# A change to a kernel

A Trainium2 kernel in raw Bass. Each change is traced through the code before it is run; then its result is given, and at the end why.

## The inputs

From the reference program:

~~~python
D_MODEL = 1024
BATCH = 1
SEQ = 256
DEPTH = 2
CHUNK = 64
N_A_LAYERS = DEPTH // 2
N_B_LAYERS = DEPTH - N_A_LAYERS
SSM_EXPAND = 2
D_INNER = SSM_EXPAND * D_MODEL
SSM_HEAD_DIM = 64
SSM_HEADS = D_INNER // SSM_HEAD_DIM
SSM_GROUPS = 8
SSM_HEADS_PER_GROUP = SSM_HEADS // SSM_GROUPS
D_STATE = 128
D_CONV = 4
CONV_DIM = D_INNER + 2 * SSM_GROUPS * D_STATE
D_IN_PROJ = 2 * D_INNER + 2 * SSM_GROUPS * D_STATE + SSM_HEADS
DT_MIN = 1e-3
DT_MAX = 1e-1
SB_HEADS = 16
SB_HEAD_DIM = D_MODEL // SB_HEADS
SB_WIDTH = SB_HEADS * SB_HEAD_DIM
Q_BLOCK = 128
D_FF = 4 * D_MODEL
DEEPNORM_ALPHA = (2 * DEPTH) ** 0.25
DEEPNORM_BETA = (8 * DEPTH) ** -0.25
LN_EPS = 1e-5
RMS_EPS = 1e-5
DEPTH_2 = 1
H_A = 8
HD_A = 64
W_A = H_A * HD_A
MOBA_BLOCK = 256
MOBA_TOPK = 3
Q_CHUNK = 64
NUM_BUCKETS = 32
MAX_EXACT = NUM_BUCKETS // 2
MAX_DISTANCE = 128
H_B = 4
HD_B = 128
W_B = H_B * HD_B
CONV_K = 4
DN_CHUNK = 64
N_GROUPS = 4
EXPERTS_PER_GROUP = 8
TOPK_IN_GROUP = 2
D_FF_EXPERT = 256
def setup_inputs(seed=0):
    out = dict(first_inputs(seed))
    for name, value in second_inputs(seed + 1).items():
        if name != "x":
            out[name + "_2"] = value
    return out
def setup_inputs(seed=0):
    import zlib
    import numpy as np
    out = dict(_drawn_inputs(seed))
    spreads = {}
    factors = {'ssm_conv_b': 3.473,
     'rel_bias_2': 3.225,
     'final_norm_w_2': 7.716,
     'norm1_w_2': 8.0,
     'norm2_w_2': 5.204,
     'b_mod_2': 3.135,
     'onorm_w_2': 8.0,
     'b_rg_2': 8.0,
     'b_re_2': 45.626}
    for name, (base, spread) in spreads.items():
        noise = np.random.default_rng([zlib.crc32(name.encode()), seed]).standard_normal(out[name].shape)
        drawn = base * np.exp(spread * noise) if base else spread * noise
        out[name] = jnp.asarray(drawn.astype(out[name].dtype))
    for name, factor in factors.items():
        out[name] = (out[name] * factor).astype(out[name].dtype)
    return out
~~~

## The kernel

This version passes the check below. Parts that the changes do not touch are left out, as marked.

~~~python
from contextlib import ExitStack
import concourse.bass as bass
from concourse import mybir
F32 = mybir.dt.float32
F32R = mybir.dt.float32r
ACT = mybir.ActivationFunctionType
ALU = mybir.AluOpType
AX_X = mybir.AxisListType.X
P = 128
T = 256
TT = T // P
D = 1024
# ... lines 13 to 15 left out
RMS_EPS = 1e-5
# ... lines 17 to 19 left out
XT_TILES = D_INNER // P
GROUPS = 8
# ... lines 22 to 39 left out
CONST = {}
# ... lines 41 to 45 left out
CONST_W = _n
COLS = {}
# ... lines 48 to 52 left out
ROWS = {}
# ... lines 54 to 111 left out
def wait(eng, sem, value):
    if isinstance(value, int) and value <= 0:
        return
    eng.wait_ge(sem, value)
# ... lines 116 to 122 left out
def build(nc, x, weights, small, consts, levels, onehot, cols, rows, ln_rows, rms_rows, b_mod, rel_bias, out):
    with ExitStack() as ctx:
        def mem(name, kib, shape, dt=F32):
            return nc.alloc_sbuf_tensor_at(name, shape, dt, offset=16512 + int(kib * 1024))
# ... lines 127 to 129 left out
        PS = ctx.enter_context(nc.psum_tensor("banks", [P, 8, 512], F32))
# ... lines 131 to 138 left out
        const = mem("const", 120, [P, CONST_W])
# ... lines 140 to 143 left out
        ident = const[:, slice(*CONST["ident"])]
        anti = const[:, slice(*CONST["anti"])]
        triu_ones = const[:, slice(*CONST["triu_ones"])]
        triu, ones = triu_ones[:, 0:128], triu_ones[:, 128:256]
        mask_neg = const[:, slice(*CONST["mask_neg"])]
        later = const[:, slice(*CONST["later"])]
        before = const[:, slice(*CONST["before"])]
        rank = const[:, slice(*CONST["rank"])]
        cc = {n: col[:, a:b] for n, (a, b) in COLS.items()}
        rr = {n: row[:, a:b] for n, (a, b) in ROWS.items()}
# ... lines 154 to 156 left out
        mhalf = tiny[:, 34:42]
# ... lines 158 to 161 left out
        dt_all = mem("dt", 202.25, [P, 64])[:, :]
        da_all = mem("da", 202.5, [P, 64])[:, :]
# ... lines 164 to 166 left out
        wsh = small_hi[:, :].rearrange("p (k n) -> p k n", k=KD)
        wsl = small_lo[:, :].rearrange("p (k n) -> p k n", k=KD)
        xbcT = mem("xbcT", 136, [P, 32, T])
        zT = mem("zT", 168, [P, XT_TILES, T])
# ... lines 171 to 179 stand in the diff
        ysq = mem("y_sq", 102, [P, 2, T])
        ysk = [mem(f"y_skip{b}", 200 + b, [P, T]) for b in range(2)]
        dt_rows = mem("dt_rows", 200, [32, T])
        rbuf = [mem(f"relu{b}", 160 + 2 * b, [P, 512]) for b in range(2)]
# ... lines 184 to 219 left out
        yrs = mx
# ... lines 221 to 270 left out
        S = Signals()
# ... lines 272 to 278 left out
        def _(sp):
            sp.dma_start(const[:, 0:P], consts[:, 0:P]).then_inc(S["x_in0"], 16)
            sp.dma_start(h[:, 0, :], x[0:P, :]).then_inc(S["x_in0"], 16)
            sp.dma_start(h[:, 1, :], x[P:T, :]).then_inc(S["x_in1"], 16)
            for u, (name, n) in enumerate(ORDER):
# ... lines 284 to 286 left out
                if u == 1:
                    sp.dma_start(const[:, P:], consts[:, P:]).then_inc(S["const_in"], 16)
                    sp.dma_start(col[:, :], cols).then_inc(S["const_in"], 16)
                if u == 3:
                    sp.dma_start(small_raw[:, :], small).then_inc(S["const_in"], 16)
                    sp.dma_start(row[:, :], rows.to_broadcast([P, ROWS_W])).then_inc(S["const_in"], 16)
# ... lines 293 to 300 left out
        def _(act):
            A = act.activation
            step = Steps(act, S["act_step"])
            def split(u):
# ... lines 305 to 307 left out
                A(hi[u % RING][:, :], raw[u % RING][:, :], ACT.Copy).then_inc(S["w_hi_done"], 1)
            def tr_high(r, n, bank):
                act.wait_ge(S["tr_done"], 4 * r + n + 1)
                A(hTh[:, 4 * (n % 2):4 * (n % 2) + 4, n // 2 * P:(n // 2 + 1) * P], tr_bank(n, bank), ACT.Copy
# ... lines 312 to 318 left out
            def softplus(n, ready, before=0):
                act.wait_ge(S[ready[0]], ready[1])
                step(A(st[:, 0:n], sx[:, 0:n], ACT.Abs))
                A(st[:, 0:n], st[:, 0:n], ACT.Exp, scale=-1.0).then_inc(S[ready[2]], 1)
                act.wait_ge(S[ready[2]], before + 1)
                A(sw[:, 0:n], st[:, 0:n], ACT.Ln, bias=1.0).then_inc(S[ready[2]], 1)
            to_T(0)
            act.wait_ge(raw_ready[0], 16)
            for c in range(2):
                A(unit_half(hi[0], c), unit_half(raw[0], c), ACT.Copy).then_inc(S[("first_hi", "w_hi_done")[c]], 1)
            for j in range(1, AHEAD):
# ... lines 330 to 336 stand in the diff
                for c in range(2):
                    ct = 2 * n + c
                    A(acc[n % 2][:, c, :], PS[:, n % 4, c * T:(c + 1) * T], ACT.Identity,
                      bias=cc["conv_b"][:, ct:ct + 1], scale=cc["conv_w"][:, 4 * ct + 3:4 * ct + 4]
# ... lines 341 to 343 left out
                A(xbcT[:, 2 * n:2 * n + 2, :], acc[n % 2][:, :, :], ACT.Silu).then_inc(S["silu_done"], 1)
                if n == DT_AFTER:
                    act.wait_ge(S["narrow_mm"], 1)
                    A(dt_rows[:, :], PS[0:32, 4, 0:T], ACT.Copy).then_inc(S["narrow_sb"], 1)
                if n == DT_AFTER + 2:
                    act.preload_act_table_set("natural_log_exp_and_others")
                    step(A(rr["a_log"], rr["a_log"], ACT.Exp))
                    softplus(64, ("dt_read", 1, "dt_exp"))
            def z_read(n):
                act.wait_ge(S["unit_done"], at("in", 16 + n) + 1)
                A(zT[:, 2 * n:2 * n + 2, :], PS[:, (1, 7)[n % 2], :].rearrange("p (c t) -> p c t", c=2), ACT.Silu
# ... lines 355 to 366 stand in the diff
                    A(yTh[:, c, g, :], zT[:, 2 * g + c, :], ACT.Copy).then_inc(S["yhi"], 1)
            def decay(hp):
                g = hp // 2
                if hp % 2 == 0:
                    act.wait_ge(S["cb_mm"], g + 1)
                    wait(act, S["m_ready"], 2 * g - 2)
# ... lines 373 to 386 stand in the diff
                    y_square((hp - 3) // 2)
                if hp % 2 == 0 and hp >= 6:
# ... lines 389 to 396 stand in the diff
                for n in range(first, first + count):
                    split(at(name, n) + AHEAD)
            def relu(m, e):
# ... lines 400 to 404 left out
            def rows_high(m, t):
                act.wait_ge(S["rows_tr"], 2 * m + t + 1)
                for e in range(2):
                    last = A(aTh[e][:, :, t * P:(t + 1) * P], tr_bank(0, 2 + t)[:, 2 * e:2 * e + 2, :], ACT.Copy)
                last.then_inc(S["act_hi"], 1)
            def mlp(m):
                name = f"mlp{m}"
                def high(e):
                    act.wait_ge(S["sq2_done"], CHUNKS * m + e + 1)
                    act.wait_ge(S["unit_done"], mlp_down_at(m, e - 2) + 1)
                    A(aTh[e % 2][:, :, :], sbuf[e % 2][:, :].rearrange("p (c t) -> p c t", c=2), ACT.Copy
# ... lines 416 to 447 left out
            def v_part(c):
                act.wait_ge(S["unit_done"], at("v", 2 * c + 1) + 1)
                for t in range(TT):
                    A(V[:, t, 512 * c:512 * c + 512], PS[:, 4 + 2 * c + t, :], ACT.Copy).then_inc(S["v_read"], 1)
# ... lines 452 to 454 left out
            def kq_read(i, bank):
                act.wait_ge(S["unit_done"], kq_at(i) + 1)
                dst, scale = ((kT, 1.0), (qT, 0.125))[i % 2]
                A(dst[:, i // 2 * 2:i // 2 * 2 + 2, :], PS[:, bank, :].rearrange("p (c t) -> p c t", c=2),
                  ACT.Copy, scale=scale).then_inc(S["kq_read"], 1)
# ... lines 460 to 462 left out
            def o_high(p):
                act.wait_ge(S["att_values"], p + 1)
                A(oTh[:, p, :], PS[:, 4, 0:T], ACT.Copy).then_inc(S["att_oT_hi"], 1)
            def soft(p):
                a = abuf[p % 2][:, :, :]
                act.wait_ge(S["att_scores"], p + 1)
                wait(act, S["att_top"], p - 1)
# ... lines 470 to 473 left out
                A(a, a, ACT.Ln, bias=1.0).then_inc(S["att_read"], 1)
            def weights_of(p):
                act.wait_ge(S["att_normed"], p + 1)
                A(wbuf[p % 2][:, :, :], wbuf[p % 2][:, :, :], ACT.Exp).then_inc(S["att_weight"], 1)
# ... lines 478 to 516 left out
            for t in range(TT):
                A(va[:, t, :], PS[:, 4 + t, :], ACT.Copy).then_inc(S["v_read"], 1)
# ... lines 519 to 525 left out
            A(bg_rows[:, :], PS[0:8, 4, 0:T], ACT.Copy).then_inc(S["narrow_sb"], 1)
            act.wait_ge(S["small_read"], 2 + 1)
# ... lines 528 to 531 left out
            for n in range(4):
# ... lines 533 to 535 left out
                if n < 2:
                    A(qaT[:, 2 * n:2 * n + 2, :], x, ACT.Copy, scale=0.125).then_inc(S["qk_read"], 1)
                else:
                    A(kaT[:, 2 * n - 4:2 * n - 2, :], x[:, :, ::-1], ACT.Copy).then_inc(S["qk_read"], 1)
# ... lines 540 to 559 left out
            def probT(n):
                act.wait_ge(S["att_second"], SB_PAIRS + n + 1)
                wait(act, S["att_values"], SB_PAIRS + n - 1)
                A(pTb[n % 2][:, :], PS[:, 2 + n % 2, 0:384], ACT.Copy).then_inc(S["att_read"], 1)
            def ya_high(p):
                act.wait_ge(S["att_values"], SB_PAIRS + 2 * p + 2)
                A(yaTh[:, p, :], PS[:, 4 + p % 2, 0:T], ACT.Copy).then_inc(S["att_oT_hi"], 1)
            def s_exp(n):
                act.wait_ge(S["att_top"], SB_PAIRS + n + 1)
                wait(act, S["att_second"], SB_PAIRS + n - 1)
# ... lines 570 to 589 left out
            for i, n in enumerate(L2_ORDER):
                act.wait_ge(S["l2_bc"], i + 1)
                last = A(rn[:, 2 * n:2 * n + 2, :], PS[:, n, :].rearrange("p (c t) -> p c t", c=2), ACT.Ln,
                         bias=l2r[:, 0:1])
            step(last)
            for n in L2_ORDER:
                A(rn[:, 2 * n:2 * n + 2, :], rn[:, 2 * n:2 * n + 2, :], ACT.Exp, scale=-0.5).then_inc(S["l2_rstd"], 1)
            act.wait_ge(S["small_read"], 4 + 1)
            A(ecum, ncum, ACT.Exp, scale=-1.0).then_inc(S["small_act"], 1)
            for t in range(TT):
                act.wait_ge(S["dec_arg"], t + 1)
                d = LT[:, 4 * t:4 * t + 4, :]
                A(d, d, ACT.Exp).then_inc(S["dec_exp"], 1)
            gate_sigmoid(0)
            for t in range(TT):
                act.wait_ge(S["n_tr"], t + 1)
                A(NT[:, 4 * t:4 * t + 4, :], tr_bank(0, 2 + t), ACT.Copy).then_inc(S["n_read"], 1)
            gate_sigmoid(1)
            for m in range(1, 7):
                for t in range(TT):
# ... lines 610 to 612 left out
                    A(Ub[:, 4 * t:4 * t + 4, :], tr_bank(0, t), ACT.Copy).then_inc(S["u_read"], 1)
                    if m >= 2:
                        act.wait_ge(S["xt_tr"], 2 * (m - 1) + t - 1)
                        A(XiT[:, 4 * t:4 * t + 4, :], tr_bank(0, 4 + t), ACT.Copy).then_inc(S["xt_copied"], 1)
                split(at("gate", m - 1) + AHEAD)
            for n, dst, b in ((1, vn0, 2), (2, S1, 3), (3, R, 2)):
                act.wait_ge(S["vn_mm"], n)
                A(dst[:, :, :], tr_bank(0, b), ACT.Copy).then_inc(S["vn_sb"], 1)
            act.wait_ge(S["o_mm"], 1)
            A(ob[:, 0, :], PS[:, 4, :], ACT.Copy).then_inc(S["o_part"], 1)
            gate_sigmoid(2)
            act.wait_ge(S["o_mm"], 2)
            A(ob[:, 1, :], PS[:, 5, :], ACT.Copy).then_inc(S["o_part"], 1)
# ... lines 626 to 628 left out
            for t in range(TT):
                act.wait_ge(S["yb_tr"], t + 1)
                A(ybTh[:, :, t * P:(t + 1) * P], tr_bank(0, 4 + t), ACT.Copy).then_inc(S["yb_hi"], 1)
# ... lines 632 to 650 left out
            A(rsc[:, 10:12], rsc[:, 10:12], ACT.Exp).then_inc(S["small_act"], 1)
# ... lines 652 to 654 left out
            def group_high(g, half, bank=7):
                act.wait_ge(S["tr_done"], 28 + 2 * g + half + 1)
                A(hgh[g % 2][:, 4 * half:4 * half + 4, :], tr_bank(0, bank), ACT.Copy).then_inc(S["tr_hi"], 1)
            def moe(nt):
# ... lines 659 to 662 left out
                def y_high(g):
                    for c in range(2):
                        act.wait_ge(S["yg_sb"], 2 * g + c + 1)
                        A(ygh[:, 512 * c:512 * c + 512], yg[:, 512 * c:512 * c + 512], ACT.Copy).then_inc(S["yg_hi"], 1)
# ... lines 667 to 695 left out
            act.wait_ge(S["small_read"], 6 + 1)
# ... lines 697 to 708 left out
        def _(pe):
# ... lines 710 to 781 left out
            def small_columns(b, rows, n):
                for t in range(TT):
                    last = pe.transpose(PS[:, b, T + 64 * t:T + 64 * t + n], rows[:, t * P:(t + 1) * P],
                                        ident[0:n, 0:n])
# ... lines 786 to 794 left out
            for n in range(16):
                wait(pe, S["conv_done"], n - 3)
# ... lines 797 to 800 left out
                if n == DT_AFTER + 1:
                    pe.wait_ge(S["narrow_sb"], 1)
                    small_columns(4, dt_rows, 32).then_inc(S["small_mm"], 1)
            da = da_all.rearrange("p (t n) -> p t n", t=TT)
            pe.wait_ge(S["da_done"], 1)
# ... lines 806 to 813 stand in the diff
                for c in range(4):
                    last = pe.transpose(tr_bank(n, X_BANKS[n % 4])[:, c, :], xbcT[:, k + c, t * P:(t + 1) * P], ident)
                last.then_inc(S["xtr_done"], 1)
# ... lines 817 to 827 left out
            pe.wait_ge(S["small_read"], 2)
            pe.wait_ge(S["x_read"], 8)
            def scores(g):
                wait(pe, S["cb_read"], g)
                b, c = xbcT[:, 16 + g, :], xbcT[:, 24 + g, :]
                mm(PS[:, 0, 0:256], b[:, 0:P], c, start=True, stop=True)
                mm(PS[:, 0, 256:384], b[:, P:T], c[:, P:T], start=True, stop=True).then_inc(S["cb_mm"], 1)
# ... lines 835 to 843 stand in the diff
                wait(pe, S["y_read"], hp - 1)
                for c in range(2):
                    o, n, m = PS[64 * c:64 * c + 64, 4 + hp % 2, 0:T], 2 * hp + c, dec[hp % 3][:, c, :]
                    mm(o, X[:, 0, 64 * n:64 * n + 64], m[:, 0:T], start=True, stop=False)
                    last = mm(o[:, P:T], X[:, 1, 64 * n:64 * n + 64], m[:, T:T + P], start=False, stop=True)
# ... lines 849 to 866 stand in the diff
                return tile_N(at("out", n), t, yT, 4 * (n % 4), 4, [[PS[:, b, :] for b in OUT_BANKS[n // 4]]],
                              n % 4 == 0, n % 4 == 3)
            def out_unit(n):
# ... lines 870 to 881 left out
            for hp in range(PAIRS):
# ... lines 883 to 886 left out
                if hp < 12:
                    z_half(2 + hp // 2, hp % 2)
                head_y(hp)
                if hp >= 12:
# ... lines 891 to 906 stand in the diff
            def mod_sum(i, bank, parts=range(4)):
                for c in parts:
                    mm(PS[:, bank + c, :], ones, mod[:, 2 * i + c // 2, 512 * (c % 2):512 * (c % 2) + 512], start=True,
                       stop=True).then_inc(S["mod_sum"], 1)
            def mlp(m, r, between):
# ... lines 912 to 919 left out
                def rows_to_T(t):
                    pe.wait_ge(S["sq2_done"], CHUNKS * m + t + 1)
                    for c in range(4):
                        last = pe.transpose(tr_bank(0, 2 + t)[:, c, :], sbuf[t][:, c * P:(c + 1) * P], ident)
# ... lines 924 to 949 left out
                wait(pe, S["mod_read"], 8 * m)
# ... lines 951 to 976 left out
            def sb_scores(p):
                wait(pe, S["sb_zl"], p - 1)
# ... lines 979 to 989 left out
            def sb_sums(p):
                pe.wait_ge(S["att_top"], p + 1)
                wait(pe, S["att_normed"], p)
# ... lines 993 to 998 left out
            def sb_values(p):
                pe.wait_ge(S["att_weight"], p + 1)
                wait(pe, S["att_oT_lo"], p)
# ... lines 1002 to 1063 left out
            mm(PS[0:H_A, 0, 0:TABLE_W], relb[:, :], tabs[:, 0:TABLE_W], start=True, stop=True
               ).then_inc(S["small_mm"], 1)
# ... lines 1066 to 1072 left out
            for n in range(4):
                unit_T(at(("qa", "ka")[n // 2], n % 2), hT, [PS[:, n, c * T:(c + 1) * T] for c in range(2)])
                if n == 0:
                    pe.wait_ge(S["narrow_sb"], 2)
                    small_columns(4, bg_rows, 8).then_inc(S["small_mm"], 1)
# ... lines 1078 to 1094 left out
            def s_scores(n):
                p, r = n // 2, slice(64 * (n % 2), 64 * (n % 2) + 64)
                wait(pe, S["att_top"], SB_PAIRS + n - 1)
# ... lines 1098 to 1100 left out
            def s_probT(n):
                pe.wait_ge(S["att_normed"], SB_PAIRS + n + 1)
                wait(pe, S["att_read"], SB_PAIRS + n - 1)
# ... lines 1104 to 1106 left out
            def s_values(n):
                p = n // 2
                pe.wait_ge(S["att_read"], SB_PAIRS + n + 1)
                wait(pe, S["att_oT_lo"], SB_PAIRS + p - 1)
# ... lines 1111 to 1114 left out
            pe.wait_ge(S["small_read"], 2 + 1)
# ... lines 1116 to 1132 left out
            pe.wait_ge(S["da_done"], 2)
            for t in range(TT):
                last = mm(PS[:, 0, 4 * t:4 * t + 4], triu, gdec[:, 4 * t:4 * t + 4], start=True, stop=True)
            last.then_inc(S["small_mm"], 1)
# ... lines 1137 to 1143 left out
            for t in range(TT):
                for n in range(H_B):
                    last = mm(PS[:, 4 + t, n * P:(n + 1) * P], gdec[:, 4 * t + n:4 * t + n + 1].to_broadcast([P, P]),
                              triu, start=True, stop=True)
                last.then_inc(S["gb_mm"], 1)
            pe.wait_ge(S["small_read"], 4 + 1)
# ... lines 1150 to 1191 left out
            for m in range(1, 7):
                for t in range(TT):
# ... lines 1194 to 1196 left out
                    if m >= 2:
                        wait(pe, S["xt_copied"], 2 * (m - 2) + t - 1)
# ... lines 1199 to 1201 left out
                for t in range(TT):
                    pe.wait_ge(S["u_read"], 2 * m + t - 1)
                    wait(pe, S["xt_copied"], 2 * (m - 1) + t - 1)
# ... lines 1205 to 1268 left out
            logits(1).then_inc(S["small_mm"], 1)
# ... lines 1270 to 1277 left out
            mm(PS[:, 2, 8:12], ones, oh[:, 1, :], start=False, stop=True).then_inc(S["small_mm"], 1)
# ... lines 1279 to 1288 left out
            def moe(nt):
# ... lines 1290 to 1331 left out
                def scatter_half(g, t):
                    wait(pe, S["sc_read"], 2 * g + t)
# ... lines 1334 to 1344 left out
                if nt == 1:
# ... lines 1346 to 1350 left out
                    last.then_inc(S["small_mm"], 1)
# ... lines 1352 to 1357 left out
                for e in range(EXPERTS + 1):
# ... lines 1359 to 1361 left out
                    if 1 <= e < EXPERTS:
                        wait(pe, S["gu_done"], gated_by(e - 2 if nt == 1 else e - 1, nt))
# ... lines 1364 to 1373 left out
                    if e >= 1:
                        before_g, last_n = divmod(e - 1, 8)
                        if nt == 1 and last_n == 0:
                            wait(pe, S["yg_sb"], 2 * before_g)
# ... lines 1378 to 1383 left out
            pe.wait_ge(S["small_read"], 6 + 1)
# ... lines 1385 to 1390 left out
        def _(dve):
            tt, ts, stt = dve.tensor_tensor, dve.tensor_scalar, dve.scalar_tensor_tensor
# ... lines 1393 to 1399 left out
            def tr_low(r, n, bank):
                dve.wait_ge(S["tr_hi"], 4 * r + n + 1)
                a = (slice(None), slice(4 * (n % 2), 4 * (n % 2) + 4), slice(n // 2 * P, (n // 2 + 1) * P))
                tt(hTl[a], tr_bank(n, bank), hTh[a].bitcast(F32), ALU.subtract).then_inc(S["tr_lo"], 1)
# ... lines 1404 to 1409 left out
            def softplus(out, n, s, before=0):
                dve.wait_ge(s, before + 1)
                step(ts(su[:, 0:n], st[:, 0:n], 1.0, None, ALU.add))
                step(ts(sv[:, 0:n], su[:, 0:n], -1.0, None, ALU.add))
                step(tt(sv[:, 0:n], st[:, 0:n], sv[:, 0:n], ALU.subtract))
# ... lines 1415 to 1417 left out
                step(tt(sv[:, 0:n], sv[:, 0:n], sw[:, 0:n], ALU.add))
                step(stt(out, sx[:, 0:n], 0.0, sv[:, 0:n], ALU.max, ALU.add))
            to_T(0)
            for c in range(2):
                dve.wait_ge(S[("first_hi", "w_hi_done")[c]], 1)
                tt(unit_half(lo[0], c), unit_half(raw[0], c), unit_half(hi[0], c).bitcast(F32), ALU.subtract
# ... lines 1424 to 1426 left out
            dve.wait_ge(S["small_hi_done"], 2)
            tt(small_lo[:, :], small_raw[:, :], small_hi[:, :].bitcast(F32), ALU.subtract
               ).then_inc(S["small_lo_done"], 1)
            for n in range(16):
                dve.wait_ge(S["conv_first"], 2 * n + 2)
                for c in range(2):
                    for b in range(1, 4):
                        k = 4 * (2 * n + c) + 3 - b
                        a = acc[n % 2][:, c, b:T]
                        last = stt(a, PS[:, n % 4, c * T:(c + 1) * T - b], cc["conv_w"][:, k:k + 1], a, ALU.mult,
                                   ALU.add)
                        if not (c == 1 and b == 3):
                            step(last)
# ... lines 1440 to 1448 stand in the diff
                    dve.wait_ge(S["small_mm"], 1)
                    tt(sx.rearrange("p (t n) -> p t n", t=TT),
                       PS[:, 4, T:T + 128].rearrange("p (t n) -> p t n", t=TT)[:, :, 0:32],
                       rr["dt_bias"].rearrange("p (o n) -> p o n", o=1).to_broadcast([P, TT, 32]), ALU.add
                       ).then_inc(S["dt_read"], 1)
# ... lines 1454 to 1460 stand in the diff
                tt(X[:, t, k * P:(k + 4) * P].rearrange("p (n d) -> p n d", d=64),
                   PS[:, X_BANKS[n % 4], :].rearrange("p (n d) -> p n d", d=64),
                   dt_all[:, 32 * t + 2 * k:32 * t + 2 * k + 8].rearrange("p (n o) -> p n o", o=1
                                                                         ).to_broadcast([P, 8, 64]),
# ... lines 1465 to 1467 left out
            def decay_arg(hp):
                dve.wait_ge(S["csb_done"], hp + 1)
                wait(dve, S["y_done"], hp - 2)
                for c in range(2):
                    n, o = 2 * hp + c, PS[:, 2 + hp % 2, c * T:(c + 1) * T]
                    stt(dec[hp % 3][:, c, 0:T], o, ncs[:, n:n + 1], mask_neg, ALU.add, ALU.add)
                    last = stt(dec[hp % 3][:, c, T:T + P], o[:, P:T], ncs[:, 32 + n:33 + n], mask_neg[:, 0:P],
                               ALU.add, ALU.add)
                last.then_inc(S["d_read"], 1)
            def skip(hp):
                dve.wait_ge(S["y_done"], hp + 1)
# ... lines 1479 to 1493 stand in the diff
                    dve.wait_ge(S["yhi"], 2 * g + c + 1)
                    tt(yTl[:, 2 * g + c, :], zT[:, 2 * g + c, :], yTh[:, c, g, :].bitcast(F32), ALU.subtract
                       ).then_inc(S["ylo"], 1)
# ... lines 1497 to 1499 left out
            for hp in range(PAIRS):
# ... lines 1501 to 1503 left out
                if hp == 0:
                    split(at("in", 17) + AHEAD)
                if hp % 2 == 1 and hp < 12:
# ... lines 1507 to 1523 stand in the diff
            split(at("out") + 3 + AHEAD)
            def plain_splits(name, count, first=0):
                for n in range(first, first + count):
# ... lines 1527 to 1529 left out
            def ln_sum(r, t, last_unit, banks, parts=(0, 1)):
# ... lines 1531 to 1533 left out
                for c, s in halves()[parts[0]:parts[-1] + 1]:
                    b = (OUT_BANKS if r == 0 else O_BANKS)[c][t] if r in (0, 2) else banks + 2 * c + t
                    last = stt(pre[:, t, s], h[:, t, s], ALPHA, PS[:, b, :], ALU.mult, ALU.add)
                step(last)
            def ln_stats(t):
# ... lines 1539 to 1542 left out
                ts(veps[:, t:t + 1], mv[:, t, 1:2], LN_EPS, None, ALU.add).then_inc(S["ln_var"], 1)
            def ln_gain(r, t):
                dve.wait_ge(S["row_in"], 16 * r + 16)
                step(stt(pre[:, t, :], pre[:, t, :], mv[:, t, 0:1], ln_row[:, 0, :], ALU.subtract, ALU.mult))
            def ln_bias(r, t):
                dve.wait_ge(S["ln_rstd"], TT * r + t + 1 if r < 3 else 6 + 2 * t + 1)
                for c, s in halves():
                    stt(h[:, t, s], pre[:, t, s], rstd[:, t:t + 1], ln_row[:, 1, s], ALU.mult, ALU.add
# ... lines 1551 to 1578 left out
            def mlp(m, mods):
                name = f"mlp{m}"
                def low(e):
                    dve.wait_ge(S["act_hi"], CHUNKS * m + e + 1)
                    tt(aTl[e % 2][:, :, :], sbuf[e % 2][:, :].rearrange("p (c t) -> p c t", c=2),
                       aTh[e % 2][:, :, :].bitcast(F32), ALU.subtract).then_inc(S["act_lo"], 1)
# ... lines 1585 to 1623 left out
            dve.tensor_copy(ident_r[:, :], ident).then_inc(S["sb_const"], 1)
            ts(past_r[:, :], before, -1.0, -NEG, ALU.add, ALU.mult).then_inc(S["sb_const"], 1)
# ... lines 1626 to 1633 left out
            def negative(p):
                dve.wait_ge(S["att_read"], p + 1)
                wait(dve, S["att_second"], p - 1)
                stt(nbuf[p % 2][:, :, :], scores_of(p), 0.0, abuf[p % 2][:, :, :], ALU.max, ALU.add
                    ).then_inc(S["att_top"], 1)
            def positive(p):
                dve.wait_ge(S["att_top"], p + 1)
                wait(dve, S["att_values"], p - 1)
                tt(wbuf[p % 2][:, :, :], scores_of(p), nbuf[p % 2][:, :, :], ALU.subtract).then_inc(S["sb_zl"], 1)
            def normed(p):
# ... lines 1644 to 1646 left out
                tt(w, w, PS[:, 6:8, 0:384], ALU.subtract).then_inc(S["att_normed"], 1)
# ... lines 1648 to 1673 left out
            def rms_mean(r, t):
                dve.wait_ge(S["rms_sq"], TT * r + t + 1)
                ts(veps[:, t:t + 1], ms8[:, t:t + 1], 1.0 / D, EPS2, ALU.mult, ALU.add).then_inc(S["ln_var"], 1)
# ... lines 1677 to 1702 left out
            dve.wait_ge(S["small_mm"], 2 + 1)
# ... lines 1704 to 1708 left out
            dve.wait_ge(S["small_mm"], 3 + 1)
            dve.tensor_copy(bg, PS[:, 4, T:T + 128].rearrange("p (t n) -> p t n", t=TT)[:, :, 0:8]
                            ).then_inc(S["small_read"], 1)
            dve.wait_ge(S["small_read"], 2 + 1)
            tt(sx[:, 0:8].rearrange("p (t n) -> p t n", t=TT), bg[:, :, 4:8],
               rr["dt_bias2"].rearrange("p (o n) -> p o n", o=1).to_broadcast([P, TT, 4]), ALU.add
               ).then_inc(S["small_read"], 1)
            softplus(gdec, 8, S["dt_exp"], 2)
            stt(gdec.rearrange("p (t n) -> p t n", t=TT), gdec.rearrange("p (t n) -> p t n", t=TT), -1.0,
                rr["a_log2"].rearrange("p (o n) -> p o n", o=1).to_broadcast([P, TT, 4]), ALU.mult, ALU.mult
                ).then_inc(S["da_done"], 1)
# ... lines 1720 to 1733 left out
            def s_max(n):
                dve.wait_ge(S["att_scores"], SB_PAIRS + n + 1)
                wait(dve, S["att_weight"], SB_PAIRS + 2 * n - 2)
# ... lines 1737 to 1740 left out
                ts(nmx[:, 2 * n:2 * n + 2], mx[:, 2 * n:2 * n + 2], -1.0, None, ALU.mult).then_inc(S["att_top"], 1)
# ... lines 1742 to 1771 left out
            dve.wait_ge(S["small_mm"], 4 + 1)
            ts(ncum, PS[:, 0, 0:8], -1.0, None, ALU.mult).then_inc(S["small_read"], 1)
            dve.wait_ge(S["small_read"], 4 + 1)
# ... lines 1775 to 1817 left out
            for t in range(TT):
# ... lines 1819 to 1821 left out
                tt(XiT[:, b, :], wide(ident), XiT[:, b, :], ALU.subtract).then_inc(S["x_upd"], 1)
            for m in range(1, 7):
                for t in range(TT):
# ... lines 1825 to 1827 left out
                    tt(x[:, b, :], x[:, b, :], tr_bank(0, bank), ALU.subtract).then_inc(S["x_upd"], 1)
# ... lines 1829 to 1844 left out
            ts(rs8, rs8, 1.0 / P, EPS2, ALU.mult, ALU.add).then_inc(S["o_stat"], 1)
# ... lines 1846 to 1863 left out
            def mix(t):
# ... lines 1865 to 1868 left out
                for c, s in halves():
                    tt(mm_a[:, t, s], mm_a[:, t, s], gate_b[:, t, s], ALU.add).then_inc(S["h_half"], 1)
# ... lines 1871 to 1876 left out
            def residual(t):
# ... lines 1878 to 1882 left out
                tt(h[:, t, :], h[:, t, :], pre[:, t, :], ALU.add).then_inc(S["res_done"], 1)
# ... lines 1884 to 1903 left out
            dve.wait_ge(S["small_mm"], 5 + 1)
            tt(lg[:, :, :], PS[:, 0, 0:128].rearrange("p (t n) -> p t n", t=TT)[:, :, 0:36],
               rr["b_route"].rearrange("p (o n) -> p o n", o=1).to_broadcast([P, TT, 36]), ALU.add
               ).then_inc(S["small_read"], 1)
            dve.wait_ge(S["small_read"], 5 + 1)
            step(dve.reduce_max(rsc[:, 0:2], lg[:, :, 0:4], axis=AX_X))
            ts(rsc[:, 2:4], rsc[:, 0:2], -1.0, None, ALU.mult).then_inc(S["rt_max"], 1)
# ... lines 1911 to 1922 left out
            tt(rsc[:, 10:12], rsc[:, 10:12], rsc[:, 8:10], ALU.subtract).then_inc(S["rt_max"], 1)
# ... lines 1924 to 1936 left out
            dve.wait_ge(S["small_mm"], 6 + 1)
            step(dve.tensor_copy(place[:, 0:12], PS[:, 2, 0:12]))
            step(dve.reduce_max(place[:, 12:13], place[:, 8:12], axis=AX_X))
            dve.tensor_copy(most[:, :], place[:, 12:13]).then_inc(S["small_read"], 1)
# ... lines 1941 to 1949 left out
            dve.wait_ge(S["small_read"], 6 + 1)
            def moe(nt):
                def low(e):
                    dve.wait_ge(S["act_hi"], 32 + e + 1)
                    tt(eTl[e % 2][:, :, 0:nt * P], PS[:, 2, 0:2 * nt * P].rearrange("p (c t) -> p c t", c=2),
                       eTh[e % 2][:, :, 0:nt * P].bitcast(F32), ALU.subtract).then_inc(S["act_lo"], 1)
# ... lines 1956 to 1981 left out
                def y_low(g):
                    for c, s in halves():
                        dve.wait_ge(S["yg_hi"], 2 * g + c + 1)
                        tt(ygl[:, s], yg[:, s], ygh[:, s].bitcast(F32), ALU.subtract).then_inc(S["yg_lo"], 1)
                def add_half(g, t):
                    dve.wait_ge(S["sc_mm"], 2 * g + t + 1)
                    a = h[:, t, :].rearrange("p (c n) -> p c n", c=2)
                    tt(a, a, PS[:, 5:7, :], ALU.add).then_inc(S["sc_read"], 1)
                if nt == 1:
# ... lines 1991 to 1996 left out
                    dve.wait_ge(S["small_mm"], 7 + 1)
# ... lines 1998 to 2021 left out
                if nt == 1:
                    last_y()
                    y_low(3)
                    for c, s in halves():
                        for t in range(TT):
                            dve.wait_ge(S["sc_last"], 2 * c + t + 1)
                            tt(h[:, t, s], h[:, t, s], PS[:, LAST_BANKS[t][c], :], ALU.add).then_inc(S["moe_done"], 1)
                else:
# ... lines 2030 to 2033 left out
                    for c, s in halves():
                        for t in range(TT):
                            tt(h[:, t, s], h[:, t, s], pre[:, t, s], ALU.add).then_inc(S["moe_done"], 1)
# ... lines 2037 to 2041 left out
            for t in range(TT):
                dve.wait_ge(S["rms_sq"], 2 * TT + TT + t + 1)
                tt(ms8[:, 2 * t:2 * t + 1], ms8[:, 2 * t:2 * t + 1], ms8[:, 2 * t + 1:2 * t + 2], ALU.add
                   ).then_inc(S["ms_sum"], 1)
                dve.wait_ge(S["ms_sum"], t + 1)
                ts(veps[:, t:t + 1], ms8[:, 2 * t:2 * t + 1], 1.0 / D, EPS2, ALU.mult, ALU.add).then_inc(S["ln_var"], 1)
            for t in range(TT):
                dve.wait_ge(S["ln_rstd"], 12 + t + 1)
                dve.wait_ge(S["final_in"], 16)
                for s in [slice(0, D)] if t == 0 else [slice(0, 512), slice(512, D)]:
                    stt(fin[:, t, s], h[:, t, s], rstd[:, t:t + 1], final_row[:, s], ALU.mult, ALU.mult
# ... lines 2053 to 2058 stand in the diff
            def gated(hp):
# ... lines 2060 to 2069 stand in the diff
                d = dec[hp % 3][:, :, :]
                pool.tensor_tensor(d, d, cbs[hp // 2 % 2][:, :].rearrange("p (o n) -> p o n", o=1
                                                                          ).to_broadcast([P, 2, 384]),
# ... lines 2073 to 2083 stand in the diff
                pool.dma_start(mraw[n % 2][:, :, :].rearrange("p s n -> p (s n)"), weights[FIRST[f"mod{n // 4}"] + n % 4]
                               ).then_inc(S[f"mod_raw{n % 2}"], 16)
            def rstd_of(first, tiles=(0, 1)):
                for n, t in enumerate(tiles):
                    pool.wait_ge(S["ln_var"], first + n + 1)
                    pool.tensor_tensor(rstd[:, t:t + 1], veps[:, t:t + 1], mhalf[:, 0:1], ALU.pow
                                       ).then_inc(S["ln_rstd"], 1)
            def layer_norm(r):
                wait(pool, S["h_half"], 4 * r)
                pool.dma_start(ln_row[:, :, :].rearrange("p a d -> p (a d)"),
                               ln_rows[r:r + 1, :].to_broadcast([P, 2 * D])).then_inc(S["row_in"], 16)
# ... lines 2095 to 2108 left out
            pool.dma_start(rms_row[0][:, :], rms_rows[:, 0:D].to_broadcast([P, D])).then_inc(S["rms_rows_in"], 16)
# ... lines 2110 to 2113 left out
            pool.dma_start(rms_row[1][:, :], rms_rows[:, D:2 * D].to_broadcast([P, D])).then_inc(S["rms_rows_in"], 16)
# ... lines 2115 to 2141 left out
            pool.tensor_tensor(rs8, rs8, mhalf, ALU.pow).then_inc(S["o_rstd"], 1)
# ... lines 2143 to 2148 left out
            pool.dma_start(final_row[:, :], rms_rows[:, 2 * D:3 * D].to_broadcast([P, D])).then_inc(S["final_in"], 16)
# ... lines 2150 to 2245 left out
~~~

## The check

Each version is built for the chip and then run in the instruction-level simulator with its race detector on. The run must end, and the outputs must be finite and agree with the reference within bounds. A version can fail by a data race, a semaphore race, a deadlock, NaN or inf, wrong values, a read of memory that it has not written, or a refusal by the build. The simulator fills memory that was never written with NaN and refuses most reads of bytes that still belong to an earlier tile.

## Change 1, to the kernel above

~~~diff
--- before.py
+++ after.py
@@ -171,9 +171,9 @@
         X = mem("X", 184, [P, TT, D_INNER])
         yTh = mem("yT_hi", 152, [P, 2, GROUPS, T], F32R)
         yTl = mem("yT_lo", 136, [P, XT_TILES, T], F32R)
-        csT_hi = mem("sums_hi", 128, [32, T], F32R)
-        csT_lo = mem("sums_lo", 129, [32, T], F32R)
-        pick = mem("pick", 202, [32, 32], F32R)
+        csT = mem("sums_parts", 128, [64, T], F32R)
+        da_twice = mem("da_twice", 129, [P, 128])[:, :]
+        pick = mem("pick", 202, [64, 32], F32R)
         acc = [mem(f"conv{b}", 184 + 2 * b, [P, 2, T]) for b in range(2)]
         dec = [mem(f"decay{b}", (96, 99, 130)[b], [P, 2, 384]) for b in range(3)]
         cbs = [mem(f"cb{b}", 133 + 1.5 * b, [P, 384]) for b in range(2)]
@@ -330,7 +330,8 @@
                 split(j)
             act.wait_ge(S["const_in"], 64)
             A(small_hi[:, :], small_raw[:, :], ACT.Copy).then_inc(S["small_hi_done"], 1)
-            A(pick[:, :], const[0:32, 0:32], ACT.Copy).then_inc(S["small_hi_done"], 1)
+            A(pick[0:32, :], const[0:32, 0:32], ACT.Copy)
+            A(pick[32:64, :], const[32:64, 32:64], ACT.Copy).then_inc(S["small_hi_done"], 1)
             A(cc["c"], cc["c"], ACT.Silu)
             for n in range(16):
                 act.wait_ge(S["unit_done"], at("in", n) + 1)
@@ -355,12 +356,18 @@
                   ).then_inc(S["z_done"], 1)
                 split(at("in", 16 + n) + AHEAD)
             act.wait_ge(S["small_mm"], 1 + 1)
-            A(csT_hi[:, :], PS[0:32, 6, 0:T], ACT.Copy).then_inc(S["csT_done"], 1)
+            A(csT[:, :], PS[0:64, 6, 0:T], ACT.Copy).then_inc(S["csT_done"], 1)
             z_read(0)
             def y_square(g):
                 act.wait_ge(S["yg_done"], 2 * g + 2)
                 wait(act, S["ms_done"], g)
                 A(ysq[:, :, :], zT[:, 2 * g:2 * g + 2, :], ACT.Square).then_inc(S["sq_done"], 1)
+            def y_root(g):
+                act.wait_ge(S["ms_done"], g + 1)
+                r = xbcT[:, 2 * g + 1, :]
+                A(r, PS[:, 6, 0:T], ACT.Ln, scale=1.0 / 256, bias=yrs[:, 0:1]).then_inc(S["ms_read"], 1)
+                act.wait_ge(S["ms_read"], g + 1)
+                A(r, r, ACT.Exp, scale=-0.5).then_inc(S["y_rstd"], 1)
             def y_high(g):
                 for c in range(2):
                     act.wait_ge(S["yn_done"], 2 * g + c + 1)
@@ -373,14 +380,17 @@
                     A(cbs[g % 2][:, :], PS[:, 0, 0:384], ACT.Copy).then_inc(S["cb_read"], 1)
                 act.wait_ge(S["d_read"], hp + 1)
                 A(dec[hp % 3][:, :, :], dec[hp % 3][:, :, :], ACT.Exp).then_inc(S["exp_done"], 1)
+            act.wait_ge(S["y_eps"], 1)
+            act.preload_act_table_set("natural_log_exp_and_others")
             decay(0)
             for hp in range(PAIRS):
                 if hp < PAIRS - 1:
                     decay(hp + 1)
-                if hp == 0:
-                    z_read(1)
-                if hp % 2 == 1 and hp < 12:
-                    z_read(2 + hp // 2)
+                if hp % 2 == 1 and hp >= 5:
+                    y_root((hp - 5) // 2)
+                if hp == 0 or (hp % 2 == 1 and hp < 12):
+                    z_read(2 + hp // 2 if hp else 1)
+                    act.preload_act_table_set("natural_log_exp_and_others")
                 if hp in (13, 15):
                     split(at("out") + hp // 2 - 6 + AHEAD)
                 if hp % 2 == 1 and hp >= 3:
@@ -389,8 +399,10 @@
                     y_high((hp - 6) // 2)
             y_high(5)
             y_square(GROUPS - 1)
+            y_root(6)
             split(at("out") + 2 + AHEAD)
             y_high(6)
+            y_root(7)
             y_high(7)
             split(at("out") + 3 + AHEAD)
             def plain_splits(name, count, first=0):
@@ -806,8 +818,9 @@
             mm(PS[:, 5, 0:32], triu, da[:, 0, :], start=True, stop=True)
             mm(PS[:, 5, 32:64], ones, da[:, 0, :], start=True, stop=False)
             mm(PS[:, 5, 32:64], triu, da[:, 1, :], start=False, stop=True)
-            mm(PS[0:32, 6, 0:T], da[:, 0, :], triu_ones, start=True, stop=False)
-            mm(PS[0:32, 6, P:T], da[:, 1, :], triu, start=False, stop=True).then_inc(S["small_mm"], 1)
+            twice = da_twice.rearrange("p (t n) -> p t n", t=TT)
+            mm(PS[0:64, 6, 0:T], twice[:, 0, :], triu_ones, start=True, stop=False)
+            mm(PS[0:64, 6, P:T], twice[:, 1, :], triu, start=False, stop=True).then_inc(S["small_mm"], 1)
             def x_rows(n):
                 pe.wait_ge(*(S["conv_done"], 13 + n) if n < 4 else (S["x_read"], n - 3))
                 t, k = n // 4, 4 * (n % 4)
@@ -835,9 +848,8 @@
             def running(hp):
                 wait(pe, S["d_read"], hp - 1)
                 for c in range(2):
-                    o, one = PS[:, 2 + hp % 2, c * T:(c + 1) * T], pick[:, 2 * hp + c:2 * hp + c + 1].to_broadcast([32, P])
-                    mm(o, one, csT_hi[:, :], start=True, stop=False)
-                    last = mm(o, one, csT_lo[:, :], start=False, stop=True)
+                    o, one = PS[:, 2 + hp % 2, c * T:(c + 1) * T], pick[:, 2 * hp + c:2 * hp + c + 1].to_broadcast([64, P])
+                    last = mm(o, one, csT[:, :], start=True, stop=True)
                 last.then_inc(S["csb_done"], 1)
             def head_y(hp):
                 pe.wait_ge(S["m_ready"], hp + 1)
@@ -849,18 +861,10 @@
                 last.then_inc(S["y_done"], 1)
             def group_sums(g):
                 pe.wait_ge(S["sq_done"], g + 1)
-                wait(pe, S["yn_done"], 2 * g)
-                for t in range(TT):
-                    for c in range(2):
-                        last = mm(PS[:, 6, t:t + 1], ysq[:, c, t * P:(t + 1) * P], ones[:, 0:1],
-                                  start=c == 0, stop=c == 1)
+                wait(pe, S["ms_read"], g)
+                for c in range(2):
+                    last = mm(PS[:, 6, 0:T], ones, ysq[:, c, :], start=c == 0, stop=c == 1)
                 last.then_inc(S["ms_done"], 1)
-            def group_scale(g):
-                pe.wait_ge(S["y_rstd"], g + 1)
-                for t in range(TT):
-                    last = mm(PS[:, 6, T + t * P:T + (t + 1) * P],
-                              yrs[:, 2 * g + t:2 * g + t + 1].to_broadcast([P, P]), ident, start=True, stop=True)
-                last.then_inc(S["ms_wide"], 1)
             yT = [lambda k: yTh[:, k % 2, k // 2, :], lambda k: yTl[:, k, :]]
             def out_tile(n, t):
                 pe.wait_ge(S["ylo"], 4 * (n % 4) + 4)
@@ -891,16 +895,12 @@
                     out_early(hp - 12)
                 if hp % 2 == 0 and hp >= 4:
                     group_sums((hp - 4) // 2)
-                if hp % 2 == 1 and hp >= 5:
-                    group_scale((hp - 5) // 2)
             out_tile(1, 0)
             group_sums(GROUPS - 2)
             out_tile(1, 1).then_inc(S["unit_done"], 1)
-            group_scale(GROUPS - 2)
             out_tile(5, 0)
             group_sums(GROUPS - 1)
             out_tile(5, 1).then_inc(S["unit_done"], 1)
-            group_scale(GROUPS - 1)
             out_unit(2)
             out_unit(6)
             last_two(lambda n, t: out_tile(3 + 4 * n, t))
@@ -1440,9 +1440,13 @@
                 last.then_inc(S["conv_done"], 1)
                 if n == DT_AFTER + 3:
                     softplus(dt_all, 64, S["dt_exp"])
-                    stt(da_all.rearrange("p (t n) -> p t n", t=TT), dt_all.rearrange("p (t n) -> p t n", t=TT), -1.0,
-                        rr["a_log"].rearrange("p (o n) -> p o n", o=1).to_broadcast([P, TT, 32]), ALU.mult, ALU.mult
-                        ).then_inc(S["da_done"], 1)
+                    step(stt(da_all.rearrange("p (t n) -> p t n", t=TT), dt_all.rearrange("p (t n) -> p t n", t=TT),
+                             -1.0, rr["a_log"].rearrange("p (o n) -> p o n", o=1).to_broadcast([P, TT, 32]), ALU.mult,
+                             ALU.mult))
+                    for c in range(2):
+                        last = dve.tensor_copy(da_twice.rearrange("p (t o n) -> p t o n", t=TT, o=2)[:, :, c, :],
+                                               da_all.rearrange("p (t n) -> p t n", t=TT))
+                    last.then_inc(S["da_done"], 1)
                 if n < 15:
                     split(at("in", n) + AHEAD)
                 if n == DT_AFTER + 1:
@@ -1454,7 +1458,7 @@
             dve.wait_ge(S["small_mm"], 1 + 1)
             ts(ncs, PS[:, 5, 0:64], -1.0, None, ALU.mult).then_inc(S["small_read"], 1)
             dve.wait_ge(S["csT_done"], 1)
-            tt(csT_lo[:, :], PS[0:32, 6, 0:T], csT_hi[:, :].bitcast(F32), ALU.subtract).then_inc(S["small_read"], 1)
+            tt(csT[32:64, :], PS[32:64, 6, 0:T], csT[32:64, :].bitcast(F32), ALU.subtract).then_inc(S["small_read"], 1)
             for n in range(8):
                 t, k = n // 4, 4 * (n % 4)
                 dve.wait_ge(S["xtr_done"], n + 1)
@@ -1479,15 +1483,11 @@
                 wait(dve, S["yg_done"], hp - 1)
                 stt(ysk[hp % 2][:, :], xbcT[:, hp, :], cc["skip"][:, hp:hp + 1], PS[:, 4 + hp % 2, 0:T], ALU.mult,
                     ALU.add).then_inc(S["y_read"], 1)
-            def mean_square(g):
-                dve.wait_ge(S["ms_done"], g + 1)
-                ts(yrs[:, 2 * g:2 * g + 2], PS[:, 6, 0:2], 1.0 / 256, RMS_EPS, ALU.mult, ALU.add
-                   ).then_inc(S["ms_read"], 1)
             def y_norm(g):
-                dve.wait_ge(S["ms_wide"], g + 1)
+                dve.wait_ge(S["y_rstd"], g + 1)
                 for c in range(2):
                     ct = 2 * g + c
-                    stt(zT[:, ct, :], zT[:, ct, :], cc["norm_w"][:, ct:ct + 1], PS[:, 6, T:2 * T], ALU.mult,
+                    stt(zT[:, ct, :], zT[:, ct, :], cc["norm_w"][:, ct:ct + 1], xbcT[:, 2 * g + 1, :], ALU.mult,
                         ALU.mult).then_inc(S["yn_done"], 1)
             def y_low(g):
                 for c in range(2):
@@ -1507,17 +1507,13 @@
                     split(at("in", 18 + hp // 2) + AHEAD)
                 if hp in (13, 15):
                     split(at("out") + hp // 2 - 6 + AHEAD)
-                if hp % 2 == 0 and hp >= 4:
-                    mean_square((hp - 4) // 2)
                 if hp % 2 == 1 and hp >= 7:
                     y_low((hp - 7) // 2)
                 if hp % 2 == 1 and hp >= 5:
                     y_norm((hp - 5) // 2)
-            mean_square(6)
             y_low(5)
             split(at("out") + 2 + AHEAD)
             y_norm(6)
-            mean_square(7)
             y_low(6)
             y_norm(7)
             y_low(7)
@@ -2053,6 +2049,7 @@
                         ).then_inc(S["fin_ready"], 1)
         @block.gpsimd
         def _(pool):
+            pool.memset(yrs, RMS_EPS).then_inc(S["y_eps"], 1)
             pool.memset(l2r, EPS2).then_inc(S["l2_eps"], 1)
             pool.memset(mhalf, -0.5).then_inc(S["pool_init"], 1)
             pool.wait_ge(S["pool_init"], 1)
@@ -2060,10 +2057,6 @@
                 pool.wait_ge(S["y_read"], hp + 1)
                 pool.wait_ge(S["z_done"], hp // 2 + 1)
                 pool.tensor_tensor(zT[:, hp, :], ysk[hp % 2][:, :], zT[:, hp, :], ALU.mult).then_inc(S["yg_done"], 1)
-            def y_rstd(g):
-                pool.wait_ge(S["ms_read"], g + 1)
-                a = yrs[:, 2 * g:2 * g + 2]
-                pool.tensor_tensor(a, a, mhalf[:, 0:2], ALU.pow).then_inc(S["y_rstd"], 1)
             for hp in range(PAIRS):
                 pool.wait_ge(S["exp_done"], hp + 1)
                 pool.wait_ge(S["cb_read"], hp // 2 + 1)
@@ -2073,11 +2066,8 @@
                                    ALU.mult).then_inc(S["m_ready"], 1)
                 if hp >= 1:
                     gated(hp - 1)
-                if hp % 2 == 1 and hp >= 5:
-                    y_rstd((hp - 5) // 2)
             gated(PAIRS - 1)
-            for g in range(6, GROUPS):
-                y_rstd(g)
+            pool.wait_ge(S["ms_done"], GROUPS)
             pool.dma_start(h[:, :, :], x.rearrange("(t p) d -> p t d", p=P)).then_inc(S["x_again"], 16)
             def mod_load(n):
                 wait(pool, S["mod_part"], n - 1)
~~~

### Trace

1. The diff in order.
- Memory: `csT_hi`/`csT_lo` become `csT` [64, 256] F32R at 128 KiB; `da_twice` [128, 128] goes at 129; `pick` grows to 64 rows at 202.
- ACT setup: two `pick` copies, one increment of `small_hi_done`.
- ACT `csT` read: 64 rows of bank 6.
- New `y_root(g)`: bank 6 to `xbcT[:, 2g+1, :]`, semaphores `ms_done`, `ms_read`, `y_rstd`; table preloads; wait on `y_eps`; calls at hp 5, 7, .. 15 and twice in the tail.
- PE: doubled sums into bank 6; `running` becomes one matmul per half; `group_sums` writes 256 broadcast columns; `group_scale` and `ms_wide` go.
- DVE: fills `da_twice`; subtracts rows 32:64 of `csT` in place; `mean_square` goes; `y_norm` reads SBUF.
- Pool: memset of `yrs`; `y_rstd` goes; `x_again` load waits on `ms_done` 8.

2. Space. `csT` takes 256*4 = 1024 bytes, 128 to 129 KiB. `da_twice` takes 512 bytes, 129 to 129.5; `dec[2]` starts at 130. `pick` takes 128 bytes from 202, below `dt_all` at 202.25 and above `ysk[1]`, which ends at 202. The full-height `da_twice` is written during the conv phase, earlier than the old `csT_lo`. Whether a buffer in the omitted definitions uses 129 KiB then is not printed. No printed buffer does.

3. Are both halves of `pick` identities? The old line took the 32x32 corner of the first constant block, used as identity. `const[32:64, 32:64]` is the next diagonal block of the same 128-column `ident`. Starts at partition 32 are used legally. The first copy carries no increment, but the second follows it on ACT, a strict FIFO queue per the Trainium skill on the tensor engine; the consuming matmuls come long after, behind `csT_done` and `small_read`, which later ACT instructions precede. Rows n and 32+n of column n are 1.

4. Doubled sums. `da_twice` is (t, o, n) = 2*2*32. The two copies fill o = 0 and 1, after `step(stt(...))` closes the same-engine read of `da_all`. The last copy increments `da_done`, and PE has `pe.wait_ge(S["da_done"], 1)`. `twice[:, 0, :]` is 64 wide, so rows 0:32 and 32:64 of bank 6 both hold the running sums. The first matmul starts all 256 columns; the second accumulates columns 128:256 over the same 64 partitions. The has_written bits agree.

5. High and low. ACT writes 64 rows rounded. DVE waits `csT_done` 1 and overwrites rows 32:64 with PS minus rounded, same index in and out; one input is PSUM, one SBUF, both starting at 32. `small_read` still gets exactly two increments before `pe.wait_ge(S["small_read"], 2)`. Then `pick` times `csT` with K = 64 gives hi[n] + lo[n] in one pass, the old sum. In `running`, the second half's start clears bits in the bank but not the finished data of the first half.

6. Group statistics. `mm(PS[:, 6, 0:T], ones, ysq[:, c, :])`, c = 0, 1, gives on every partition the sum over 256 channels for each token. Ln with scale 1/256 and bias 1e-5, then Exp with -0.5, is the reciprocal root. `y_norm` multiplies elementwise with token along the free dim: same orientation as the removed broadcast. `ms_read` between Ln and Exp closes the same-engine read, and also releases the bank after Ln completes.

7. Is `xbcT[:, 2g+1, :]` dead when `y_root(g)` writes it? DVE `skip(2g+1)` reads it. Chain: `ms_done` g+1 needs `sq_done` g+1, needs `yg_done` 2g+2, which is `gated(2g+1)`, which waits `y_read` 2g+2, set by that `skip`. For g = 0: tile 1, `y_read` 2. For g = 7: tile 15, `y_read` 16. The x-row transposes finished before the `x_read` 8 wait. The B and C tiles, 16 to 31, are untouched. Closed.

8. `yTl` sits at 136 KiB, on the same bytes: tile 2g+1 of `yTl` is the scale tile. Can `y_low(g)` overwrite it while `y_norm(g)` reads? The c = 1 write waits `yhi` 2g+2, `y_high` for that waits `yn_done` 2g+2, and both `y_norm` reads are then complete. The c = 0 write goes to tile 2g, not the scale. Closed by `act.wait_ge(S["yn_done"], 2 * g + c + 1)`.

9. Is there a cycle? At ACT hp = 5: `decay(6)`, `y_root(0)`, `z_read(4)`, `y_square(1)`. `y_root(0)` needs PE's `group_sums(0)` at hp = 4, which needs `y_square(0)` from ACT hp = 3. `group_sums(1)` at PE hp = 6 needs `ms_read` 1 from `y_root(0)`, and `sq_done` 2 just after it. The new tie is that `y_root(0)` stands behind `decay(6)`, which needs `decay_arg(6)` on DVE ahead of `y_norm(0)` at DVE hp = 5. The call is in the omitted lines at the loop's head; every printed statement of the body follows them, and `y_norm` is last, so the call there precedes it. A middle trip, hp = 9, repeats this with g = 2.

10. Tail. ACT: hp = 15 does `y_root(5)` (`group_sums(5)` at PE hp = 14) and `y_square(6)`. Then `y_high(5)`, `y_square(7)` waiting `ms_done` 7, `y_root(6)`, split, `y_high(6)`, `y_root(7)`, `y_high(7)`. PE: `group_sums(6)` needs `sq_done` 7 and `ms_read` 6, both met. `group_sums(7)` needs `sq_done` 8 and `ms_read` 7, from `y_root(6)`. `out_tile(1, ·)` and `out_tile(5, ·)` need `ylo` 8. DVE: `y_norm(6)`, `y_low(6)` waiting `yhi` 14, then `y_norm(7)` waiting `y_rstd` 8. `y_high(6)` precedes `y_root(7)` and needs only `y_norm(6)`. No cycle. PE's last out tiles need `ylo` 16, which implies the last bank 6 read.

11. Pool. With `y_rstd` gone, `ms_done` 8 alone guards the `h` reload. It implies PE's last `ysq` read and, in PE order, the last `head_y`, hence all reads of `dec` and `X`. Old ordering also implied DVE's `y_norm(6)`, but that engine's `zT`, `yTl` work for group 7 was still pending in the old version too, so those regions could not be targets. The offsets of `h` and `mraw` are not printed.

12. `yrs` is `mx`, now set at kernel start and read from hp = 5 on; ACT waits `y_eps` 1. The printed writer of `mx` is `s_max`, much later, and ordered through `y_rstd` and `y_norm`. Its exact bytes, and thus any early alias, are not shown. In-place zT: `y_norm(g)` follows `y_square(g)` through `ms_done` and `y_rstd`.

13. Engine rules: ACT reads PSUM and writes fp32 SBUF; a [P, 1] bias is legal; Pool touches SBUF only. Each of `ms_read`, `y_rstd`, `y_eps` has one incrementing engine. Preloads after each Silu restore the set holding exp and ln, named by the Trainium skill on ScalarE.

14. Nothing followed to a failure. The riskiest new access is the scale in `xbcT[:, 2g+1, :]`, under `yTl`; the `yg_done` and `yn_done` waits close both ends. What remains is unseen placement at 129 KiB and of `mx`. The forecast is a pass.

Verdict before the run: it passes the check (chance of passing: 82 in 100).

### Result

The version passed the check. It also gave the right result on a Trainium2 chip.

## Why change 1 passed

A near version failed with a data race:

~~~text
RaceCondition: Single-core race (core 0)
WRITE(yT_lo_85) without proper synchronization with prior op READ(xbcT_81) which is DVE instruction #255, but this WRITE is only synchronized with DVE instructions through #254.
[cut]
~~~

From that version to this one:

~~~diff
--- before.py
+++ after.py
@@ -365,5 +365,5 @@
             def y_root(g):
                 act.wait_ge(S["ms_done"], g + 1)
-                r = xbcT[:, 2 * g, :]
+                r = xbcT[:, 2 * g + 1, :]
                 A(r, PS[:, 6, 0:T], ACT.Ln, scale=1.0 / 256, bias=yrs[:, 0:1]).then_inc(S["ms_read"], 1)
                 act.wait_ge(S["ms_read"], g + 1)
@@ -1488,5 +1488,5 @@
                 for c in range(2):
                     ct = 2 * g + c
-                    stt(zT[:, ct, :], zT[:, ct, :], cc["norm_w"][:, ct:ct + 1], xbcT[:, 2 * g, :], ALU.mult,
+                    stt(zT[:, ct, :], zT[:, ct, :], cc["norm_w"][:, ct:ct + 1], xbcT[:, 2 * g + 1, :], ALU.mult,
                         ALU.mult).then_inc(S["yn_done"], 1)
             def y_low(g):
~~~

The easiest place to break is the home of the group scale. `y_root(g)` writes it into `xbcT`, and `yTl` starts at the same 136 KiB with tiles of the same size, so `xbcT` tile k and `yTl` tile k are the same bytes.

`y_norm(g)` reads the scale twice, for c = 0 and c = 1. `y_low(g)` then writes `yTl` tile 2g after `yhi` 2g+1. `y_high` raises that after `yn_done` 2g+1, so this wait proves only the c = 0 read complete. Tile 2g+1 is written after `yhi` 2g+2, hence after `yn_done` 2g+2, when both reads are complete. `r = xbcT[:, 2 * g + 1, :]` therefore puts the scale under the later write.

The near version kept the scale in tile 2g. Its message has a `yT_lo` write against an `xbcT` read by DVE instruction #255, synchronized only through #254. These are likely the c = 0 write of `y_low` and the c = 1 read of `y_norm`, one `yn_done` short. Both are on DVE. The message shows that queue order was not accepted as completion. The tile's old value is dead too: `skip(2g+1)` raises `y_read` 2g+2, which `gated(2g+1)` needs before `yg_done` 2g+2, `y_square(g)` and `y_root(g)`.

The overlap and counts come from the code; the need for a completion wait comes from the message. The near version on a chip: not run.

The trace in hindsight. The forecast was right. Step 8 decided it, with step 7 for the tile's old contents.

Step 11 is false in "`ms_done` 8 alone guards the `h` reload": Pool has by then also passed `exp_done` 16, and in `gated(PAIRS - 1)` the waits on `y_read` 16 and `z_done` 8.

Step 12 is false in "The printed writer of `mx` is `s_max`": its printed line reads `mx` and writes `nmx`; its write of `mx` is not printed.

The pass settles the doubts about other tenants at 129 KiB, an early alias of `mx`, and the targets of the Pool loads after `ms_done` 8. Steps 2, 11 and 12 left these to omitted lines. Step 9 also rested on an unseen `decay_arg` call, and the completed run shows no deadlock there.

To carry over. When a scratch value moves into a dead tile that a later buffer overlays, check that the wait before that tile's overwrite counts the last read of the scratch, even when reader and writer share the Vector queue.
